# A change to a kernel

A Trainium2 kernel in raw Bass. Each change is traced through the code before it is run; then its result is given, and at the end why.

## The inputs

From the reference program:

~~~python
D_MODEL = 1024
BATCH = 1
SEQ = 512
DEPTH = 2
N_MIXERS = 2
HEAD_DIM_A = 64
DIL_GROUPS = ((128, 1), (512, 4), (2048, 16))
HEADS_PER_GROUP_A = 6
N_HEADS_A = HEADS_PER_GROUP_A * len(DIL_GROUPS)
WIDTH_A = N_HEADS_A * HEAD_DIM_A
N_BUCKETS = 32
T5_MAX_DISTANCE = 1024
N_HEADS_B = 16
QK_NOPE_DIM = 64
QK_ROPE_DIM = 32
V_HEAD_DIM = 64
Q_LORA_RANK = 256
KV_LORA_RANK = 128
WIDTH_B = N_HEADS_B * V_HEAD_DIM
IN_B = Q_LORA_RANK + KV_LORA_RANK + QK_ROPE_DIM + WIDTH_B
ROPE_THETA = 10000.0
Q_BLOCK = 128
DEPTH_A = (DEPTH + N_MIXERS - 1) // N_MIXERS
DEPTH_B = DEPTH // N_MIXERS
DEEPNORM_ALPHA = (2.0 * DEPTH) ** 0.25
DEEPNORM_BETA = (8.0 * DEPTH) ** -0.25
LN_EPS = 1e-5
RMS_EPS = 1e-6
NEG_INF = -1e30
DEPTH_2 = 4
N_MIXERS_2 = 3
N_CONV_LAYERS = (DEPTH_2 + 2) // 3
N_POOL_LAYERS = (DEPTH_2 + 1) // 3
N_ATTN_LAYERS = DEPTH_2 // 3
CONV_WIDTH = 3
POOL_WINDOWS = (2, 4, 8, 16)
N_POOL_GROUPS = len(POOL_WINDOWS)
POOL_GROUP_CH = D_MODEL // N_POOL_GROUPS
def setup_inputs(seed=0):
    out = dict(first_inputs(seed))
    for name, value in second_inputs(seed + 1).items():
        if name != "x":
            out[name + "_2"] = value
    return out
def setup_inputs(seed=0):
    import zlib
    import numpy as np
    out = dict(_drawn_inputs(seed))
    spreads = {}
    factors = {'rel_bias': 8.0,
     'ada_b': 8.0,
     'a_w_in': 3.252,
     'a_w_out': 3.664,
     'b_q_norm': 8.0,
     'b_w_uq': 6.154,
     'b_kv_norm': 8.0,
     'lambda_k1_2': 8.0}
    for name, (base, spread) in spreads.items():
        noise = np.random.default_rng([zlib.crc32(name.encode()), seed]).standard_normal(out[name].shape)
        drawn = base * np.exp(spread * noise) if base else spread * noise
        out[name] = __import__('jax').numpy.asarray(drawn.astype(out[name].dtype))
    for name, factor in factors.items():
        out[name] = (out[name] * factor).astype(out[name].dtype)
    return out
~~~

## The kernel

This version passes the check below. Parts that the changes do not touch are left out, as marked.

~~~python
import math
from contextlib import ExitStack
import numpy as np
import concourse.bass as bass
from concourse import mybir
from concourse.alu_op_type import AluOpType as ALU
ACT = mybir.ActivationFunctionType
AX = mybir.AxisListType
F32 = mybir.dt.float32
F32R = mybir.dt.float32r
P = 128
S = 512
D = 1024
KD = D // P
QB = S // P
GROUPS = ((128, 1), (512, 4), (2048, 16))
NG = len(GROUPS)
# ... lines 18 to 33 left out
FFN_LAYERS = 4
POOLS = (2, 4, 8, 16)
LAMBDA_INIT = 0.8 - 0.6 * math.exp(-0.3 * 2)
A_V_BANKS = (7, 0, 1, 2)
A_GATE_BANKS = (3, 2, 3)
GRP0 = HPG
DOWN_BANKS = (4, 5, 2, 3)
C_OUT_BANKS = (0, 1, 5, 6, 2, 3, 0, 1)
LAST = HC - 1
TPC = 8
CW = TPC * P
RING = 4
WINW = P + 16
WINS = S + (QB - 1) * WINW
POOL_Z_BANKS = (0, 1, 2, 3, 4, 5, 6, 0)
POOL_BANKS = (7, 1, 2, 3, 4, 5, 6, 1)
NJ = HPG // 2
UNITS = 2 * QB
# ... lines 52 to 58 stand in the diff
CH_CONV_IN = 3 * KD
CH_CONV_OUT = KD
CH_POOL = 2
CH_C_IN = HC * 6
CH_C_OUT = KD
CH_UP = 2 * KF
CH_DOWN = 3 * KD
STAGES = [("a_in", CH_A_IN), ("a_out", CH_A_OUT), ("b_lat", CH_B_LAT), ("b_gate", CH_B_GATE),
          ("b_first", 1), ("b_v", 1), ("b_pair", CH_B_PAIR), ("b_out", CH_B_OUT),
          ("conv_in0", CH_CONV_IN), ("conv_out0", CH_CONV_OUT), ("up0", CH_UP), ("down0", CH_DOWN),
          ("pool", CH_POOL), ("up1", CH_UP), ("down1", CH_DOWN),
          ("c_in", CH_C_IN), ("c_out", CH_C_OUT), ("up2", CH_UP), ("down2", CH_DOWN),
          ("conv_in1", CH_CONV_IN), ("conv_out1", CH_CONV_OUT), ("up3", CH_UP), ("down3", CH_DOWN)]
BASE = {}
_n = 0
for _name, _k in STAGES:
    BASE[_name] = _n
    _n += _k
N_USED = _n
N_CHUNKS = -(-(N_USED + RING - 1) // RING) * RING
# ... lines 79 to 113 left out
        self.eng, self.sem, self.base, self.n = eng, sem, 0, 0
# ... lines 115 to 136 left out
def build(nc, stream, ada_w, xT, cols, table, onehot, rope, inv_count, windows, ada_late, out):
# ... lines 138 to 149 left out
    w_hi = sb("w_hi", [P, RING, CW], F32R)
    w_lo = sb("w_lo", [P, RING, CW], F32R)
# ... lines 152 to 154 left out
    w_raw = sb("w_raw", [P, RING, CW])
# ... lines 156 to 176 left out
        def take(name, shape, dt=F32):
            t = sb(name, shape, dt, at=at["n"])
            assert at["n"] + 4 * int(np.prod(shape[1:])) <= arena + ARENA, name
            at["n"] += -(-4 * int(np.prod(shape[1:])) // 32) * 32
            return t
        return take
    take = region()
    h_hi = take("h_hi", [P, KF, S], F32R)
    h_lo = take("h_lo", [P, KF, S], F32R)
    take = region()
# ... lines 187 to 192 left out
    take = region()
# ... lines 194 to 199 left out
    take = region()
# ... lines 201 to 212 left out
    pta_more = sb("pta_more", [P, 2, A_COLS], at=tmp_at)
    take = region(KA * S * 4)
    ma_hi = take("ma_hi", [P, KA, S], F32R)
    ma_lo = sb("ma_lo", [P, KA, S], F32R, at=arena + 4 * (KA * S + 4 * NG * S + 2 * NG * S + 2 * A_COLS + 2 * A_BAND))
    take = region(2 * KD * S * 4)
    cq_hi = take("cq_hi", [P, 2, S], F32R)
    cq_lo = take("cq_lo", [P, 2, S], F32R)
    ck_hi = take("ck_hi", [P, S], F32R)
    ck_lo = take("ck_lo", [P, S], F32R)
    qrope = take("qrope", [P, 2, S])
    qb_hi = take("qb_hi", [P, 2, 2, S], F32R)
    qb_lo = take("qb_lo", [P, 2, 2, S], F32R)
    kb_hi = take("kb_hi", [P, 2, 2, S], F32R)
    kb_lo = take("kb_lo", [P, 2, 2, S], F32R)
    ptb = take("ptb", [P, 3, QB, P])
    pb = sb("pb", [P, 4, S], at=sqx_at)
    vb = sb("vb", [P, QB, WB], at=u_lo_at)
# ... lines 230 to 236 stand in the diff
    qc_hi = take("qc_hi", [P, 2, 2, S], F32R)
    qc_lo = take("qc_lo", [P, 2, 2, S], F32R)
    kc_hi = take("kc_hi", [P, 2, 2, S], F32R)
    kc_lo = take("kc_lo", [P, 2, 2, S], F32R)
    vc = take("vc", [P, QB, 2 * P])
    pc = take("pc", [P, 2, 2, S])
    ptc = take("ptc", [P, 2, QB, P])
    band_c = take("band_c", [P, 2, TOE])
    vt = (take("vt", [P, S]), acc2)
    ps = nc.alloc_psum_tensor("ps", [P, 8, S], F32)
    a_bias_dram = nc.dram_tensor("dilated_bias", [HA, A_BIAS], F32, kind="Internal").ap()
    a_bias_rows = nc.dram_tensor("dilated_bias_rows", [HA, 32, A_BIAS], F32, kind="Internal").ap()
    bias_dram = nc.dram_tensor("bias_scratch", [HC, BIAS_W], F32, kind="Internal").ap()
    bias_rows = nc.dram_tensor("bias_rows", [HC, P, BIAS_W], F32, kind="Internal").ap()
    def sem(name):
        return nc.alloc_semaphore(name)
    landed = [sem(f"chunk_landed{i}") for i in range(RING)]
    hi_ready = sem("chunk_hi_ready")
    lo_ready = sem("chunk_lo_ready")
    chunk_used = sem("chunk_used")
# ... lines 257 to 334 left out
    m_ready = sem("max_ready")
    e_ready = sem("exp_ready")
    p_ready = sem("probs_ready")
    t_done = sem("probs_turned")
    t_evac = sem("probs_turned_evac")
    o_done = sem("pv_done")
    o_evac = sem("pv_evac")
    a_den_inv = sem("dilated_denominators_inverted")
    a_den_spread = sem("dilated_denominators_spread")
    a_normed = sem("dilated_outputs_normed")
    den_inv = sem("pair_denominators_inverted")
    den_spread = sem("pair_denominators_spread")
    o_normed = sem("pair_outputs_normed")
    m_split = sem("mixer_out_split")
    lat_evac = sem("lat_evac")
    k_hi_ready = sem("keys_hi_ready")
    q_read = sem("query_bank_read")
    q_hi_ready = sem("queries_hi_ready")
# ... lines 353 to 358 stand in the diff
    c_spread = sem("head_factor_spread")
    c_half_out = sem("last_head_half_ready")
    c_bank_read = sem("head_projection_read")
    c_v_turned = sem("head_values_turned")
    c_v_out = sem("head_values_ready")
    rsx_made = sem("rs_x_ready")
    out_stored = sem("out_stored")
    def bank(b, n=S, p0=0, p1=P, at=0):
        return ps[p0:p1, b, at:at + n]
    def load_chunk(sp, c, slot):
        sp.dma_start(w_raw[:, slot, :], stream[c]).then_inc(landed[slot], 16)
    def split_hi(act, c0, step=0):
# ... lines 371 to 377 stand in the diff
    def product(o, w, v, start, stop):
        nc.tensor.matmul(o, w[0], v[0], start=start, stop=False)
        nc.tensor.matmul(o, w[0], v[1], start=False, stop=False)
        return nc.tensor.matmul(o, w[1], v[0], start=False, stop=stop)
    def u_parts(k):
        return u_hi[:, k, :], u_lo[:, k, :]
    def m_parts(k):
        return m_hi[:, k, :], m_lo[:, k, :]
    def group(pe, o, c0, step, tiles, before=None, done=None, start=True, stop=True):
        seen = None
        for n, (c, t, parts) in enumerate(tiles):
            if c != seen:
                if t == 0:
                    pe.wait_ge(lo_ready, c0 + c + 1 + step)
                seen = c
            if before:
                before(n)
            last = n == len(tiles) - 1
            mm = product(o, chunk_tiles((c0 + c) % RING, t), parts, start and n == 0, stop and last)
            if last and done is not None:
                mm.then_inc(done, 1)
            elif last or tiles[n + 1][0] != c:
                mm.then_inc(chunk_used, 1)
    def group_high_first(pe, o, c, parts):
        pe.wait_ge(hi_ready, c + 1)
        for k in range(KD):
            for j in range(2):
                nc.tensor.matmul(o, chunk_tiles(c % RING, k)[0], parts(k)[j], start=k == 0 and j == 0, stop=False)
        pe.wait_ge(lo_ready, c + 1)
        for k in range(KD):
            mm = nc.tensor.matmul(o, chunk_tiles(c % RING, k)[1], parts(k)[0], start=False, stop=k == KD - 1)
        mm.then_inc(chunk_used, 1)
# ... lines 410 to 443 left out
        nc.scalar.activation(dst, bank(b), ACT.Sqrt, bias=eps[:, 0:1], scale=1.0 / width).then_inc(dev_ready, 1)
# ... lines 445 to 451 left out
    with nc.Block() as block:
        @block.sync
        def _(sp):
# ... lines 455 to 486 left out
            def four(i):
                for s in range(RING):
                    if not is_first(i):
                        sp.wait_ge(lo_ready, i * RING + s - RING + 1)
                    load_chunk(sp, i * RING + s, s)
# ... lines 492 to 499 left out
            for s in range(RING):
                sp.wait_ge(lo_ready, RING + s + 1)
                load_chunk(sp, 2 * RING + s, s)
# ... lines 503 to 513 left out
            with sp.Fori(8, N_CHUNKS // RING) as i:
# ... lines 515 to 520 left out
        def _(pool):
# ... lines 522 to 528 left out
            def four(i):
                for s in range(RING):
                    pool.wait_ge(hi_ready, i * RING + s + 1)
# ... lines 532 to 535 left out
            rounds(pool, N_CHUNKS // RING, four)
        @block.tensor
        def _(pe):
# ... lines 539 to 550 left out
            def spread_column(b, c0):
                for r in range(QB):
                    mm = pe.matmul(bank(b, P, at=r * P), bass.AP(col, c0 + r, [[32, P], [0, P]]), ident[:, :],
# ... lines 554 to 573 left out
            def opening(c0, squares):
                n.up("u", KD)
                late = 2
                for k in range(KD - late):
                    pe.wait_ge(u_ready, n["u"] - KD + k + 1)
                    for j in range(4):
                        if k == 0:
                            pe.wait_ge(lo_ready, c0 + j + 1)
                        product(bank(j), chunk_tiles((c0 + j) % RING, k), u_parts(k), k == 0, False)
                for j in range(4):
                    for k in range(KD - late, KD):
                        if j == 0:
                            pe.wait_ge(u_ready, n["u"] - KD + k + 1)
                        mm = product(bank(j), chunk_tiles((c0 + j) % RING, k), u_parts(k), False, k == KD - 1)
                    mm.then_inc(chunk_used, 1)
# ... lines 589 to 601 left out
            def first_tile(k):
                pe.wait_ge(u_ready, k + 1)
                for j in range(4):
                    if k == 0:
                        pe.wait_ge(lo_ready, BASE["a_in"] + j + 1)
                    mm = product(bank(j), chunk_tiles((BASE["a_in"] + j) % RING, k), u_parts(k),
                                 k == 0, k == KD - 1)
                    if k == KD - 1:
                        mm.then_inc(chunk_used, 1)
# ... lines 611 to 638 left out
            def a_project(jp, g, which):
# ... lines 640 to 642 left out
                else:
                    pe.wait_ge(bias_copied, 3)
                    if which == 0:
                        group_high_first(pe, bank(a_bank(jp, g, which)), BASE["a_in"] + 2 * g, u_parts)
                        return
                group(pe, bank(a_bank(jp, g, which)), BASE["a_in"] + A_CH * jp + 2 * g + which, 0,
                      [(0, k, u_parts(k)) for k in range(KD)])
            def a_values(jp):
# ... lines 651 to 654 left out
                c0 = BASE["a_in"] + A_CH * jp + 2 * NG
                for k in range(KD):
                    c, at = c0 + k // 2, k % 2 * NG * P
# ... lines 658 to 660 left out
                    for b in range(QB):
                        r = slice(b * P, (b + 1) * P)
                        mm = product(bank(A_V_BANKS[b], NG * P), (u_hi[:, k, r], u_lo[:, k, r]),
                                     (w_hi[:, c % RING, w], w_lo[:, c % RING, w]), k == 0, k == KD - 1)
                        if k == KD - 1 and b < QB - 1:
                            mm.then_inc(v_turned, 1)
                    if k % 2:
                        mm.then_inc(chunk_used, 1)
            def a_gate(jp, g):
# ... lines 670 to 673 left out
                group(pe, bank(A_GATE_BANKS[g]), BASE["a_in"] + A_CH * jp + 2 * NG + QB + g, 0,
                      [(0, k, u_parts(k)) for k in range(KD)])
# ... lines 676 to 716 left out
            def a_pv(j):
# ... lines 718 to 723 left out
                for g in range(NG):
                    for n, k in enumerate(range(QB) if g == 0 else (b,)):
                        at = (k if g == 0 else QB + g - 1) * P
                        for hh in range(2):
                            c = g * P + 64 * hh
                            mm = pe.matmul(ps[64 * hh:64 * hh + 64, 2 + j % 2, g * P:(g + 1) * P],
# ... lines 730 to 732 left out
            def a_spread(jp):
                pe.wait_ge(a_den_inv, jp + 1)
                pe.wait_ge(s_read, 2 * UNITS * (jp + 1))
                for b in range(QB):
                    for hh in range(2):
                        mm = pe.matmul(ps[64 * hh:64 * hh + 64, 5, b * P:(b + 1) * P],
# ... lines 739 to 772 left out
            def a_out_tile(m, k):
# ... lines 774 to 777 left out
                return product(bank(m % 4), chunk_tiles(c % RING, at), (ma_hi[:, k, :], ma_lo[:, k, :]),
                               k == 0, k == KA - 1)
            for k in range(KA):
                pe.wait_ge(m_split, k + 1)
                if k < KA - 1:
                    mm = a_out_tile(0, k)
                    if k == TPC - 1:
                        mm.then_inc(chunk_used, 1)
                    a_out_tile(1, k)
                else:
                    a_out_tile(0, k).then_inc(chunk_used, 1)
                    a_out_tile(1, k).then_inc(grp_done, 1)
            for m in range(2, KD):
                if m >= 4:
                    pe.wait_ge(out_evac, m - 3)
                for k in range(KA):
                    mm = a_out_tile(m, k)
                    if (KA * m + k) % TPC == TPC - 1 and k < KA - 1:
                        mm.then_inc(chunk_used, 1)
                mm.then_inc(chunk_used if m == KD - 1 else grp_done, 1)
                if m == 2:
# ... lines 799 to 805 stand in the diff
                group(pe, bank(5 + g % 2), BASE["b_gate"] + g, 0, [(0, k, u_parts(k)) for k in range(KD)])
# ... lines 807 to 812 stand in the diff
                if p:
                    if hh:
                        pe.wait_ge(k_evac, K0 + p + 1)
                    else:
                        pe.wait_ge(q_read, 2 * p)
                        if p >= 3:
                            pe.wait_ge(o_normed, p - 2)
                    o = bank(7)
                else:
                    pe.wait_ge(gate_ready, G0 + NPAIR - 1 + hh)
                    o = bank(5 + hh)
                group(pe, o, b_chunk(p), 0, [(0, 2 * hh, cq[0]), (0, 2 * hh + 1, cq[1])],
                      done=None if hh else grp_done)
            def b_keys(p):
                if p:
                    pe.wait_ge(q_read, 2 * p + 1)
                group(pe, bank(7), b_chunk(p), 0, [(0, 4, ck)], done=grp_done)
            def b_scores(i):
# ... lines 831 to 837 left out
                k = [t[:, p % 2, hh, :] for t in (kb_hi, kb_lo)]
# ... lines 839 to 846 left out
            def b_pv(i):
# ... lines 848 to 851 left out
                for k in range(QB):
                    for hh in range(2):
                        r = slice(64 * hh, 64 * hh + 64)
                        mm = pe.matmul(ps[r, 2 + p % 2, b * P:(b + 1) * P],
# ... lines 856 to 858 left out
            def b_spread(p):
# ... lines 860 to 863 left out
                for b in range(QB):
                    for hh in range(2):
                        mm = pe.matmul(ps[64 * hh:64 * hh + 64, 7, b * P:(b + 1) * P],
# ... lines 867 to 874 left out
            for j in range(2 * QB):
# ... lines 876 to 878 left out
                slot, w = BASE["b_v"] % RING, slice(half * S, (half + 1) * S)
                product(bank(j % 4), (ck_hi[:, b * P:(b + 1) * P], ck_lo[:, b * P:(b + 1) * P]),
                        (w_hi[:, slot, w], w_lo[:, slot, w]), True,
                        True).then_inc(v_turned if j < 2 * QB - 1 else chunk_used, 1)
# ... lines 883 to 885 left out
            for i in range(NB_BLOCKS):
                p, step = i // 8, i % 8
                if i + 2 < NB_BLOCKS:
                    b_scores(i + 2)
                if p + 1 < NPAIR and step == 2:
# ... lines 891 to 894 left out
                if p + 1 < NPAIR:
                    if step == 0:
                        b_queries(p + 1, 0)
                    if step == 4:
                        b_queries(p + 1, 1)
                if p and step == 6:
# ... lines 901 to 903 left out
            def out8(base, count0, tile_ready, order=tuple(range(KD)), after_third=None):
                for k in order:
                    tile_ready(k)
                    for m in range(2):
                        if k == order[0]:
                            pe.wait_ge(lo_ready, base + m + 1)
                        mm = product(bank(m), chunk_tiles((base + m) % RING, k), m_parts(k), k == order[0], k == order[-1])
                        if k == order[-1]:
                            mm.then_inc(chunk_used, 1)
                for m in range(2, KD):
                    if m >= 4:
                        pe.wait_ge(out_evac, count0 + m - 3)
                    group(pe, bank(m % 4), base + m, 0, [(0, k, m_parts(k)) for k in range(KD)])
# ... lines 917 to 920 left out
            def ffn(layer):
                opening(BASE[f"up{layer}"], True)
                def column(f, at, step):
                    for j in range(2):
                        group(pe, bank(at + j), BASE[f"up{layer}"] + 2 * f + j, step,
                              [(0, k, u_parts(k)) for k in range(KD)])
# ... lines 927 to 934 left out
                def down(it):
                    first = is_first(it)
                    for j in range(4):
# ... lines 938 to 940 left out
                        group(pe, bank(DOWN_BANKS[j]), BASE[f"down{layer}"] + 3 * j, it * 12,
# ... lines 942 to 945 left out
            def conv(which):
                opening(BASE[f"conv_in{which}"], True)
                def in_body(it):
                    first = is_first(it)
                    for c in range(4):
                        if not (first and c < 2):
                            pe.wait_ge(conv_read, which * KD + 4 * it + c - 1)
                        for j in range(3):
                            if first and 3 * c + j < 4:
                                continue
                            group(pe, bank(3 * (c % 2) + j), BASE[f"conv_in{which}"] + 3 * c + j, it * 12,
                                  [(0, k, u_parts(k)) for k in range(KD)])
# ... lines 958 to 963 left out
            def pool_project(g, b):
                slot, w0 = (BASE["pool"] + g // 2) % RING, g % 2 * S
# ... lines 966 to 973 left out
            for k in range(KD):
# ... lines 975 to 977 left out
                if k % 2:
# ... lines 979 to 985 left out
                    if g == 1:
                        mm.then_inc(chunk_used, 1)
            pe.wait_ge(pool_in, 1)
            pool_project(2, QB - 1)
            pool_project(3, QB - 1).then_inc(chunk_used, 1)
# ... lines 991 to 1029 left out
            def c_project(unit):
# ... lines 1031 to 1033 left out
                group(pe, bank(unit % 2), BASE["c_in"] + unit, 0, [(0, k, u_parts(k)) for k in range(KD)])
            def c_values(hd, e):
# ... lines 1036 to 1043 left out
                group(pe, bank(unit % 2 if hd else C_V_BANKS[e]), BASE["c_in"] + unit, 0,
                      [(0, k, u_parts(k)) for k in range(KD)], before=spread if hd and e else None)
# ... lines 1046 to 1084 left out
            def c_out_heads(m, k0, k1):
# ... lines 1086 to 1088 left out
                for k in range(k0, k1):
                    mm = product(bank(C_OUT_BANKS[m]), chunk_tiles((BASE["c_out"] + m) % RING, k), m_parts(k),
                                 k == 0, k == KD - 1)
                if k1 == KD:
                    mm.then_inc(chunk_used, 1)
# ... lines 1094 to 1149 left out
            for m in range(4, KD):
# ... lines 1151 to 1154 left out
                else:
                    group(pe, bank(C_OUT_BANKS[m]), BASE["c_out"] + m, 0, [(0, k, m_parts(k)) for k in range(KD)])
# ... lines 1157 to 1161 left out
        def _(act):
# ... lines 1163 to 1169 left out
            for c in range(1, RING - 1):
                split_hi(act, c)
            begun = set()
            def begin(stage):
                chunk(stage, 0)
                begun.add(stage)
            def chunk(stage, j, step=0):
                if not (stage in begun and j == 0 and is_first(step)):
                    split_hi(act, BASE[stage] + j + RING - 1, step)
# ... lines 1179 to 1207 left out
            def copy_bias(half):
                lo, hi = 2 * S * half, min(A_BIAS, 2 * S * (half + 1))
                act.wait_ge(bias_done, half + 1)
                nc.scalar.activation(bias_sb[0:HA, lo:hi],
                                     ps[0:HA, 4:6, :].rearrange("p a b -> p (a b)")[:, 0:hi - lo],
# ... lines 1213 to 1231 left out
            split_hi(act, BASE["a_in"] + RING)
            act.wait_ge(bias_done, 3)
            nc.scalar.activation(bias_sb[0:HC, A_BIAS_AT:], ps[0:HC, 4:6, :].rearrange("p a b -> p (a b)"),
# ... lines 1235 to 1242 left out
            def a_parts(jp, g, which):
# ... lines 1244 to 1246 left out
                act.wait_ge(chunk_used, BASE["a_in"] + at + 1)
# ... lines 1248 to 1254 left out
            def late_refills(jp, step):
                for _ in range(LATE_REFILLS[jp][step]):
# ... lines 1257 to 1260 left out
            def a_tanh(jp, g):
                at = A_CH * jp + 2 * NG + QB + g
                chunk("a_in", at)
                act.wait_ge(chunk_used, BASE["a_in"] + at + 1)
# ... lines 1265 to 1271 left out
            def a_turned(i):
# ... lines 1273 to 1275 left out
                nc.scalar.activation(pta_slot(i), ps[:, 0:2, :].rearrange("p a b -> p (a b)")[:, 0:A_COLS],
# ... lines 1277 to 1280 left out
            for jp in range(NJ):
# ... lines 1282 to 1289 left out
                for b in range(QB):
                    if b < QB - 1:
                        act.wait_ge(v_turned, (QB - 1) * jp + b + 1)
                    else:
                        act.wait_ge(chunk_used, BASE["a_in"] + A_CH * jp + 2 * NG + QB)
# ... lines 1295 to 1355 left out
            def scaled_parts(layer, which, windows_at=None):
                for t in range(KD):
                    act.wait_ge(x_done, n.up("xd"))
                    g0 = norm_col(layer, which, t)
                    nc.scalar.activation(u_hi[:, t, :], x[:, t, :], ACT.Copy,
                                         scale=par[:, g0:g0 + 1]).then_inc(u_hi_ready, 1)
                    if windows_at is None:
                        x_square_to_add(t)
                    else:
                        x_square(t)
                    if windows_at is not None and t >= windows_at:
                        g = t - windows_at
                        act.wait_ge(win_landed, 16)
                        nc.scalar.activation(win[:, g, :], win_raw[:, g, :], ACT.Copy).then_inc(win_ready, 1)
            layernorm_parts(0, "b_lat", True, None)
            act.dma_start(qrope[:, :, :], rope[:, 0:2, :]).then_inc(rope_landed, 16)
            act.dma_start(krope[:, :, :], rope[:, 2:4, :]).then_inc(rope_landed, 16)
            act.wait_ge(bias_stored, 16)
# ... lines 1374 to 1380 stand in the diff
                act.wait_ge(chunk_used, BASE["b_gate"] + g + 1)
                if g:
                    act.wait_ge(gate_ready, G0 + g)
                nc.scalar.activation(tmp[:, 3, :], bank(5 + g % 2), ACT.Tanh, scale=0.5).then_inc(gate_tanh, 1)
                if g == 1:
                    act_dev(act, n.up("sums"), rs[:, :], QL, eps_rms)
                    act_dev(act, n.up("sums"), rs_x[:, :], KL, eps_rms, 0)
            def b_keys(p):
                act.wait_ge(grp_done, GRP0 + 2 * p + 2)
                for hh in range(2):
                    r = slice(64 * hh, 64 * hh + 64)
                    nc.scalar.activation(kb_hi[r, p % 2, hh, :], ps[r, 7, :], ACT.Copy).then_inc(k_hi_ready, 1)
            def b_query_hi(p, hh):
                act.wait_ge(q_read, 2 * p + hh + 1)
                nc.scalar.activation(qb_hi[:, p % 2, hh, :], tmp[:, hh, :], ACT.Copy).then_inc(q_hi_ready, 1)
            def b_output_hi(p):
                act.wait_ge(o_normed, p + 1)
                nc.scalar.activation(m_hi[:, p, :], tmp[:, 2 + p % 2, :], ACT.Copy).then_inc(mb_hi_ready, 1)
# ... lines 1399 to 1409 left out
            for j in range(2 * QB):
# ... lines 1411 to 1413 left out
                else:
                    act.wait_ge(chunk_used, BASE["b_v"] + 1)
# ... lines 1416 to 1418 left out
            for i in range(NB_BLOCKS):
                p, step = i // 8, i % 8
# ... lines 1421 to 1427 left out
                if p + 1 < NPAIR:
                    if step == 0:
                        chunk("b_pair", p)
                    if step == 1:
                        b_query_hi(p + 1, 0)
                    if step == 2:
                        b_keys(p + 1)
                    if step == 5:
                        b_query_hi(p + 1, 1)
                if p >= 2 and step == 0:
# ... lines 1438 to 1448 left out
            def last_square(used, b):
                act.wait_ge(chunk_used, used)
# ... lines 1451 to 1514 left out
            for q in range(2 * QB):
                if q == 2 * QB - 1:
                    act.wait_ge(chunk_used, BASE["pool"] + 2)
# ... lines 1518 to 1596 left out
            for c in range(N_USED + RING - 1, N_CHUNKS):
                split_hi(act, c)
        @block.vector
        def _(dve):
# ... lines 1601 to 1608 left out
            ch(nc.vector.tensor_scalar(ada_base[:, 1, :], ada_base[:, 1, :], 1.0, None, ALU.add))
            dve.wait_ge(c_silu, 1)
            def ada_rows(t):
# ... lines 1612 to 1617 left out
                for k in range(1, KD - ADA_PE):
                    ins = nc.vector.scalar_tensor_tensor(out=a, in0=ada_ring[:, slot, k, :], scalar=sc[:, k:k + 1], in1=a,
                                                         op0=ALU.mult, op1=ALU.add)
# ... lines 1621 to 1625 left out
            def first_mod(k):
                dve.wait_ge(ada_turned, k + 1)
                pair = mod[:, 0:2 * KD].rearrange("p (c t) -> p c t", c=2)[:, :, k]
                nc.vector.tensor_tensor(pair, bank(7 - k % 2, 2, at=480), ada_base[:, :, k],
                                        ALU.add).then_inc(mod0_ready, 1)
# ... lines 1631 to 1643 left out
            def one_plus(i):
                ch(nc.vector.tensor_scalar(mod[:, 24 * i + 8:24 * i + 16], mod[:, 24 * i + 8:24 * i + 16], 1.0, None,
                                           ALU.add))
            dve.wait_ge(lam_exp, 1)
            ch(nc.vector.tensor_tensor(col[:, 20:21], col[:, 19:20], col[:, 18:19], ALU.subtract))
            ch(nc.vector.tensor_scalar(col[:, 20:21], col[:, 20:21], -LAMBDA_INIT, None, ALU.add))
# ... lines 1650 to 1654 left out
            def late_rows(c):
# ... lines 1656 to 1662 left out
                else:
                    ins = nc.vector.scalar_tensor_tensor(out=a, in0=late_ring[:, slot, :], scalar=sc[:, k:k + 1], in1=a,
                                                         op0=ALU.mult, op1=ALU.add)
# ... lines 1666 to 1669 left out
            def late_mod(r):
                m0 = (16, 24, 32, 40)[r]
                dve.wait_ge(late_turned, r + 1)
                ch(nc.vector.tensor_tensor(mod[:, m0:m0 + KD], bank(5).rearrange("p (m e) -> p m e", m=KD)[:, :, 0], par[:, b0 + m0:b0 + m0 + KD], ALU.add))
# ... lines 1674 to 1686 left out
            def more_rows(jp, step):
                for _ in range(LATE_ROWS[jp][step]):
                    late_rows(n.up("late") - 1)
            def a_gate(jp, g):
                dve.wait_ge(gate_tanh, NG * jp + g + 1)
                nc.vector.scalar_tensor_tensor(out=gga[:, g, :], in0=tmp[:, 3, :], scalar=1.0, in1=bank(A_GATE_BANKS[g]),
                                               op0=ALU.add, op1=ALU.mult).then_inc(gate_ready, 1)
            def a_maxima(i):
# ... lines 1695 to 1705 left out
                nc.vector.tensor_tensor_reduce(pa[:, i % 4, S:A_COLS], bank(6 + hh, 2 * P),
                                               band_a[:, hh, 7 * P:A_BAND], 1.0, -3.0e38,
                                               ALU.add, ALU.max, col[:, top + 1:top + 2]).then_inc(s_read, 1)
                dve.wait_ge(s_done, 4 * (i // 2) + 3 + hh)
                nc.vector.tensor_tensor_reduce(pa[:, i % 4, 0:S], bank(4 + hh), band_a[:, hh, o0:o0 + S], 1.0, -3.0e38,
                                               ALU.add, ALU.max, col[:, top:top + 1]).then_inc(s_read, 1)
# ... lines 1712 to 1714 left out
            def a_outputs(j):
# ... lines 1716 to 1720 left out
                nc.vector.scalar_tensor_tensor(out=ya[:, NG * jp:NG * jp + NG, at],
                                               in0=ps[:, 2 + j % 2, 0:NG * P].rearrange("p (g q) -> p g q", g=NG),
# ... lines 1723 to 1785 left out
            def add_to_sum(m):
                return nc.vector.tensor_tensor(acc[:, :], acc[:, :], x[:, m, :], ALU.add)
            def add_norm_square(layer, m):
                dve.wait_ge(ln_sq_ready, KD * layer + m + 1)
                nc.vector.tensor_tensor(acc2[:, :], acc2[:, :], sq[:, m % 2, :], ALU.add).then_inc(ln_sq_used, 1)
                dve.wait_ge(ln_sq_used, (KD - 2) * layer + m)
            def residual(m, layer, b):
                g0 = 24 * layer + 16 + m
                nc.vector.scalar_tensor_tensor(out=x[:, m, :], in0=bank(b), scalar=mod[:, g0:g0 + 1], in1=x[:, m, :],
                                               op0=ALU.mult, op1=ALU.add).then_inc(out_evac, 1)
# ... lines 1796 to 1798 left out
                elif m == 1:
                    nc.vector.tensor_tensor(acc[:, :], x[:, 0, :], x[:, 1, :], ALU.add).then_inc(acc_ready, 1)
                    residual_scaled(2)
                elif m == 2:
# ... lines 1803 to 1807 left out
                    ch(nc.vector.tensor_tensor(acc[:, :], x[:, 0, :], x[:, 1, :], ALU.add))
# ... lines 1809 to 1824 left out
            def layernorm(layer, nxt_scaled):
# ... lines 1826 to 1839 left out
                for t in range(KD):
# ... lines 1841 to 1847 left out
                    ins = nc.vector.tensor_scalar(x[:, t, :], v, par[:, b0:b0 + 1], None, ALU.add)
# ... lines 1849 to 1859 left out
            def add_square(dst, t, last):
                dve.wait_ge(sq_ready, n.up("sq"))
                nc.vector.tensor_tensor(dst[:, :], dst[:, :], sq[:, t % 2, :], ALU.add).then_inc(sq_used, 1)
# ... lines 1863 to 1871 left out
            def add_x_square(t):
# ... lines 1873 to 1875 left out
                nc.vector.tensor_tensor(acc[:, :], acc[:, :], x_square_tile(t),
                                        ALU.add).then_inc(sq_used, 2 if t == 1 else 1)
# ... lines 1878 to 1895 left out
            for m in range(KD):
                if m == 0:
                    dve.wait_ge(chunk_used, BASE["a_out"] + 2)
                elif m < KD - 1:
                    dve.wait_ge(grp_done, m)
                else:
                    dve.wait_ge(chunk_used, BASE["a_out"] + CH_A_OUT)
                residual(m, 0, m % 4)
            layernorm(0, None)
            c0 = BASE["b_lat"]
            for j in range(3):
                dve.wait_ge(chunk_used, c0 + j + 1)
                ch(nc.vector.tensor_copy(lat[:, j, :], bank(j)))
            ch(nc.vector.tensor_tensor(tmp[:, 0, :], lat[:, 0, :], lat[:, 0, :], ALU.mult))
            ch(nc.vector.tensor_tensor(tmp[:, 1, :], lat[:, 1, :], lat[:, 1, :], ALU.mult))
            nc.vector.tensor_tensor(acc[:, :], tmp[:, 0, :], tmp[:, 1, :], ALU.add).then_inc(acc_ready, 1)
            nc.vector.tensor_tensor(sq[:, 0, :], lat[:, 2, :], lat[:, 2, :], ALU.mult).then_inc(acc_ready, 1)
            def b_gate(g):
                dve.wait_ge(gate_tanh, VE0 + g + 1)
                nc.vector.scalar_tensor_tensor(out=ggb[:, g, :], in0=tmp[:, 3, :], scalar=1.0, in1=bank(5 + g % 2),
                                               op0=ALU.add, op1=ALU.mult).then_inc(gate_ready, 1)
            def normed(hi, lo, src, g0, factor, at):
                for dst in (tmp[:, at, :], hi):
# ... lines 1919 to 1935 stand in the diff
            dve_rs(dve, ch, n.up("dev"), rs[:, :])
            b_gate(2)
            for j in range(2):
                normed(cq_hi[:, j, :], cq_lo[:, j, :], lat[:, j, :], COLS["q_norm"] + j, rs[:, :], j)
            b_gate(3)
            dve_rs(dve, ch, n.up("dev"), rs_x[:, :])
            b_gate(4)
            normed(ck_hi[:, :], ck_lo[:, :], lat[:, 2, :], COLS["kv_norm"], rs_x[:, :], 0)
            nc.vector.memset(col[:, 30:31], 0.0).then_inc(lat_evac, 1)
            for g in range(5, NPAIR):
                b_gate(g)
            def b_query_read(p, hh):
                nc.vector.tensor_tensor(tmp[:, hh, :], bank(7 if p else 5 + hh), qrope[:, hh, :],
                                        ALU.mult).then_inc(q_read, 1)
            def b_query_lo(p, hh):
                dve.wait_ge(q_hi_ready, 2 * p + hh + 1)
                nc.vector.tensor_tensor(qb_lo[:, p % 2, hh, :], tmp[:, hh, :], qb_hi[:, p % 2, hh, :].bitcast(F32),
                                        ALU.subtract).then_inc(q_evac, 1)
            def b_key_lo(p, hh):
                dve.wait_ge(k_hi_ready, 2 * p + hh + 1)
                r = slice(64 * hh, 64 * hh + 64)
                ins = nc.vector.tensor_tensor(kb_lo[r, p % 2, hh, :], ps[r, 7, :], kb_hi[r, p % 2, hh, :].bitcast(F32),
# ... lines 1958 to 1979 left out
            for hh in range(2):
                if hh == 0:
                    dve.wait_ge(grp_done, GRP0 + 1)
                else:
                    dve.wait_ge(chunk_used, b_chunk(0) + 1)
# ... lines 1985 to 1990 left out
            for i in range(NB_BLOCKS):
                p, step = i // 8, i % 8
# ... lines 1993 to 1997 left out
                if step == 0 and p:
                    b_denominators(p - 1)
                if step == 1 and more:
                    dve.wait_ge(grp_done, GRP0 + 2 * (p + 1) + 1)
                    b_query_read(p + 1, 0)
                elif step == 2:
# ... lines 2004 to 2007 left out
                elif step == 3 and more:
                    b_key_lo(p + 1, 0)
                    b_key_lo(p + 1, 1)
                elif step == 4 and p:
                    b_output(p - 1)
                elif step == 5 and more:
                    dve.wait_ge(chunk_used, b_chunk(p + 1) + 1)
                    b_query_read(p + 1, 1)
                elif step == 6 and more:
                    b_query_lo(p + 1, 1)
                if step == 7 and p:
# ... lines 2019 to 2025 left out
            for m in range(KD):
                dve.wait_ge(chunk_used, BASE["b_out"] + m + 1)
                residual(m, 1, m % 4)
            layernorm(1, (0, 0, True))
            def finish(layer, which, nxt):
# ... lines 2031 to 2042 left out
                for t in range(KD):
                    ch.sync()
                    nc.vector.tensor_tensor(x[:, t, :], x[:, t, :], tmp[:, 2 + t % 2, :], ALU.add).then_inc(x_done, 1)
# ... lines 2046 to 2059 left out
            def ffn(layer, nxt):
                rs_of_x()
                def column(fi, at, f, step):
                    c1 = BASE[f"up{layer}"] + 2 * fi + 2 * step
                    dve.wait_ge(chunk_used, c1 + 1)
                    nc.vector.tensor_tensor(tmp[:, f, :], bank(at), rs_x[:, :], ALU.mult).then_inc(g_scaled, 1)
                    dve.wait_ge(chunk_used, c1 + 2)
                    ch(nc.vector.tensor_tensor(tmp[:, 2 + f, :], bank(at + 1), rs_x[:, :], ALU.mult))
                    dve.wait_ge(g_silu, layer * KF + fi + 1 + step)
                    ch(nc.vector.tensor_tensor(tmp[:, 2 + f, :], tmp[:, 2 + f, :], tmp[:, f, :], ALU.mult))
                    parts(h_hi[:, fi + step, :], h_lo[:, fi + step, :], tmp[:, 2 + f, :], h_done)
# ... lines 2071 to 2077 left out
                def down(it):
                    for j in range(4):
                        m = 4 * it + j
                        dve.wait_ge(chunk_used, BASE[f"down{layer}"] + 3 * m + 3)
# ... lines 2082 to 2085 left out
            def conv(which, layer, nxt):
                rs_of_x()
                def in_body(it):
                    for c in range(4):
                        ci = 4 * it + c
                        c1 = BASE[f"conv_in{which}"] + 3 * ci
                        for j in range(3):
                            dve.wait_ge(chunk_used, c1 + j + 1)
# ... lines 2094 to 2099 left out
                        ch(nc.vector.scalar_tensor_tensor(out=cv[:, 2, 1:S], in0=cv[:, 1, 0:S - 1],
                                                          scalar=par[:, bass.ds(w0, 1)], in1=cv[:, 2, 1:S],
                                                          op0=ALU.mult, op1=ALU.add))
                        ch(nc.vector.scalar_tensor_tensor(out=cv[:, 2, 0:S - 1], in0=cv[:, 1, 1:S],
                                                          scalar=par[:, bass.ds(w0 + 16, 1)], in1=cv[:, 2, 0:S - 1],
                                                          op0=ALU.mult, op1=ALU.add))
# ... lines 2106 to 2111 left out
                for m in range(KD):
                    dve.wait_ge(chunk_used, BASE[f"conv_out{which}"] + m + 1)
# ... lines 2114 to 2137 left out
            def c_queries(hd, j):
                unit = 6 * hd + j
                b = unit if hd == 0 else unit % 2
                dve.wait_ge(chunk_used, BASE["c_in"] + unit + 1)
# ... lines 2142 to 2149 left out
            def c_keys(hd, j):
                unit = 6 * hd + 2 + j
                b = unit if hd == 0 else unit % 2
                dve.wait_ge(chunk_used, BASE["c_in"] + unit + 1)
# ... lines 2154 to 2160 left out
            def c_values(hd, e):
                unit = 6 * hd + 4 + e
                dve.wait_ge(chunk_used, BASE["c_in"] + unit + 1)
# ... lines 2164 to 2167 left out
            def c_maxima(hd, b):
                if b == 0:
                    dve.wait_ge(band_c_landed, 16 * (hd + 1))
                for j in range(2):
# ... lines 2172 to 2174 left out
                    nc.vector.tensor_tensor_reduce(pc[:, b % 2, j, :], bank(5 + j), band_c[:, hd % 2, o0:o0 + S], 1.0,
                                                   -3.0e38, ALU.add, ALU.max, col[:, j:j + 1]).then_inc(s_read, 1)
                dve.wait_ge(s_read, R1 + 8 * hd + 2 * b + 2)
                nc.vector.tensor_scalar(col[:, 2:4], col[:, 0:2], -1.0, None, ALU.mult).then_inc(m_ready, 1)
            def c_probs(hd, b):
# ... lines 2180 to 2183 left out
                nc.vector.scalar_tensor_tensor(out=pc[:, b % 2, 0, :], in0=pc[:, b % 2, 1, :],
                                               scalar=col[:, 10:11], in1=pc[:, b % 2, 0, :], op0=ALU.mult,
                                               op1=ALU.add).then_inc(p_ready, 1)
# ... lines 2187 to 2245 left out
            for m in range(KD):
                dve.wait_ge(chunk_used, BASE["c_out"] + m + 1)
# ... lines 2248 to 2272 left out
def _pack(tiles, per_chunk=TPC):
    n = -(-len(tiles) // per_chunk)
    out = np.zeros((n, P, TPC, P), np.float32)
    for i, t in enumerate(tiles):
        out[i // per_chunk, :, i % per_chunk, :] = t
    return out.reshape(n, P, CW)
def _by_columns(w, columns):
    return _tiles(w, [(k, m) for m in columns for k in range(w.shape[0] // P)])
# ... lines 2281 to 2286 left out
    p = np.arange(S)
    return p // P + 4 * (p // 32 % 4) + 16 * (p % 32)
def _constants():
    delta = np.arange(BIAS_W) - (S - 1)
    hot = np.zeros((BIAS_K, A_BIAS_AT + BIAS_W), np.float32)
    hot[_buckets(delta, 128), A_BIAS_AT + np.arange(BIAS_W)] = 1.0
    delta = ((np.arange(31) - 15)[:, None] + 16 * (np.arange(SPAN) - 31)[None, :]).reshape(-1)
    hot[_buckets(delta, 1024), np.arange(A_BIAS)] = 1.0
    for g, (window, dil) in enumerate(GROUPS):
        valid = (delta % dil == 0) & (np.abs(delta) <= window // 2)
        hot[32 + g, :A_BIAS] = np.where(valid, 0.0, -1e30)
    inv_freq = np.float32(10000.0) ** (-np.arange(0, ROPE, 2, dtype=np.float32) / np.float32(ROPE))
    ang = (np.arange(S, dtype=np.float32)[None, :] * inv_freq[:, None]).astype(np.float32)
    c, s = np.cos(ang), np.sin(ang)
    cc, ss = np.concatenate([c, c]), np.concatenate([-s, s])
    rope = np.zeros((P, 4, S), np.float32)
    rope[0:64, 0] = rope[64:128, 1] = 1.0
# ... lines 2304 to 2312 stand in the diff
    windows = np.zeros((P, 4, WINS), np.float32)
    for g, w in enumerate(POOLS):
        for b in range(QB):
            first = max(0, P * b - 8)
            at = S + (b - 1) * WINW if b else 0
            for s in range(first, min(S, P * (b + 1) + 8)):
                lo, hi = max(s - w // 2, 0), min(s + w - 1 - w // 2, S - 1)
                windows[max(lo - P * b, 0):max(hi + 1 - P * b, 0), g, at + s - first] = 1.0
                if 0 <= s - P * b < P:
                    windows[s - P * b, g, at + s - first] -= hi - lo + 1
    return hot, rope, inv, windows
def kernel(**inputs):
    import concourse.bacc as bacc
    from concourse.bass_utils import run_bass_kernel_spmd
    a = {k: np.asarray(v) for k, v in inputs.items()}
    chunks = []
    w = a["a_w_in"][0]
    for jp in range(NJ):
        qk = [j * KA + NJ * g + jp for g in range(NG) for j in range(2)]
        chunks.append(_pack(_by_columns(w, qk)))
        v = np.concatenate([w[:, (2 * KA + NJ * g + jp) * P:(2 * KA + NJ * g + jp + 1) * P] for g in range(NG)], 1)
        packed = np.zeros((QB, P, CW), np.float32)
        for k in range(KD):
            packed[k // 2, :, k % 2 * NG * P:(k % 2 + 1) * NG * P] = v[k * P:(k + 1) * P]
        chunks.append(packed)
        chunks.append(_pack(_by_columns(w, [3 * KA + NJ * g + jp for g in range(NG)])))
    w = a["a_w_out"][0]
    w = np.concatenate([w[(3 * g + jp) * P:(3 * g + jp + 1) * P] for jp in range(3) for g in range(NG)])
    chunks.append(_pack(_by_columns(w, range(KD))))
    w = a["b_w_in"][0]
# ... lines 2343 to 2350 stand in the diff
    def pair_tiles(pair):
        tiles = []
        for hh in range(2):
            w = uq[:, 2 * pair + hh]
            parts = [w, w[:, NOPE:][:, swap]] if hh == 0 else [w[:, NOPE:], w[:, NOPE:][:, swap], w[:, :NOPE]]
            wq = np.concatenate(parts, 1)
            tiles += [wq[:P], wq[P:]]
        tiles.append(np.concatenate([ukv[:, 2 * pair, :NOPE], ukv[:, 2 * pair + 1, :NOPE]], 1))
        return _pack(tiles)
    chunks.append(pair_tiles(0))
    wv = ukv[:, :, NOPE:].reshape(KL, WB)
    chunks.append(_pack([wv[:, m * P:(m + 1) * P] for m in range(KD)]))
    for pair in range(1, NPAIR):
        chunks.append(pair_tiles(pair))
    chunks.append(_pack(_by_columns(a["b_w_out"][0], range(KD))))
    def ffn(i):
        wg, wu, wd = (a[f"ffn_w_{n}_2"][i] for n in ("gate", "up", "down"))
        for f in range(KF):
            chunks.append(_pack(_by_columns(wg, [f]) + _by_columns(wu, [f])))
        for m in range(KD):
            chunks.append(_pack(_by_columns(wd, [m])))
    def conv(j):
        w = a["conv_w_in_2"][j]
        for c in range(KD):
            chunks.append(_pack(_by_columns(w, [c, KD + c, 2 * KD + c])))
        chunks.append(_pack(_by_columns(a["conv_w_out_2"][j], range(KD))))
    conv(0)
    ffn(0)
    chunks.append(_pack([t for g in range(4) for t in _tiles(a["pool_w_2"][0, g], [(k, m) for k in range(2) for m in range(2)])]))
    ffn(1)
    w = a["attn_w_qkv_2"][0]
    for h in range(HC):
        chunks.append(_pack(_by_columns(w, [j * KD + 2 * h + i for j in range(3) for i in range(2)])))
    chunks.append(_pack(_by_columns(a["attn_w_o_2"][0], range(KD))))
# ... lines 2385 to 2387 left out
    stream = np.concatenate(chunks)
    assert stream.shape[0] == N_USED, (stream.shape, N_USED)
    stream = np.concatenate([stream, np.zeros((N_CHUNKS - N_USED, P, CW), np.float32)])
    w = a["ada_w"].reshape(2, KD, P, 3, KD, P)
    ada = w[0, :, :, 0:2].transpose(3, 1, 0, 2, 4).reshape(KD, P, KD, 2 * P)
    late = np.concatenate([w[i, :, :, j].reshape(KD, P, D) for i, j in ((0, 2), (1, 0), (1, 1), (1, 2))])
    col = lambda v: np.asarray(v).reshape(-1, P)
    cols = np.concatenate([col(a[k]) for k in ("c", "ada_b", "ln_g", "ln_b", "norm_g_2", "conv_w_2", "pool_scale_2",
# ... lines 2396 to 2402 left out
    hot, rope, inv, windows = _constants()
    xT = a["x"][0][_token_order()].T.reshape(KD, P, S).transpose(1, 0, 2)
    arrays = {"in_stream": stream, "in_ada": ada, "in_x": xT, "in_cols": cols, "in_table": table, "in_onehot": hot,
              "in_rope": rope, "in_inv": inv, "in_windows": windows, "in_ada_late": late}
# ... lines 2407 to 2414 left out
~~~

## The check

Each version is built for the chip and then run in the instruction-level simulator with its race detector on. The run must end, and the outputs must be finite and agree with the reference within bounds. A version can fail by a data race, a semaphore race, a deadlock, NaN or inf, wrong values, a read of memory that it has not written, or a refusal by the build. The simulator fills memory that was never written with NaN and refuses most reads of bytes that still belong to an earlier tile. The race detector takes semaphore waits and drains, with what follows from them, as order. Queue order serves between TensorE's matmuls and transposes, except in the row-tile case below; on another engine it does not order a compute instruction's write after an earlier compute instruction's read, whatever the distance. It also counts as data races, when nothing orders them, two engines on one PSUM bank and 32-partition quadrant, reads included; two matmuls from different row tiles of one tiling mode into one bank and quadrant; and two Pool instructions in which different Q7 cores both read or both write the same 16 partitions, the cores being counted from each operand's start partition. A wait on an engine's compute instruction covers its earlier compute instructions. Most reads of SBUF or PSUM bytes last written under another tensor's name are refused, padding included.

## Change 1, to the kernel above

~~~diff
--- before.py
+++ after.py
@@ -52,7 +52,7 @@
 A_CH = 13
 CH_A_IN = NJ * A_CH
 CH_A_OUT = 9
-CH_B_LAT = 5
+CH_B_LAT = 4
 CH_B_GATE = HB // 2
 CH_B_PAIR = HB // 2 - 1
 CH_B_OUT = KD
@@ -230,7 +230,7 @@
     take = region()
     lat = take("lat", [P, 3, S])
     krope = take("krope", [P, 2, S])
-    krt = take("krt", [P, 2, S])
+    krt = take("krt", [P, S])
     take = region(KD * S * 4)
     ggb = take("ggb", [P, KD, S])
     take = region(2 * KD * S * 4)
@@ -353,6 +353,8 @@
     mb_hi_ready = sem("latent_outputs_hi_ready")
     grp_done = sem("pair_group_done")
     rope_landed = sem("rope_landed")
+    kr_turned = sem("shared_key_products_ready")
+    kr_summed = sem("shared_key_summed")
     c_sq = sem("head_squares_ready")
     c_sums = sem("head_square_columns")
     c_factor = sem("head_factor_columns")
@@ -371,7 +373,7 @@
         slot = c0 % RING
         act.wait_ge(landed[slot], 16 * (c0 // RING + 1) + step * (16 // RING))
         if c0 >= RING:
-            act.wait_ge(chunk_used, c0 - RING + 1 + step)
+            act.wait_ge(chunk_used, min(c0 - RING + 1, N_USED) + step)
         nc.scalar.activation(w_hi[:, slot, :], w_raw[:, slot, :], ACT.Copy).then_inc(hi_ready, 1)
     def chunk_tiles(slot, t):
         return w_hi[:, slot, t * P:(t + 1) * P], w_lo[:, slot, t * P:(t + 1) * P]
@@ -799,7 +801,6 @@
                     layernorm_first()
             layernorm_sums(0)
             opening(BASE["b_lat"], False)
-            group(pe, bank(4), BASE["b_lat"] + 4, 0, [(0, k, u_parts(k)) for k in range(KD)])
             for g in range(NPAIR):
                 if g >= 2:
                     pe.wait_ge(gate_ready, G0 + g - 1)
@@ -807,6 +808,8 @@
                 if g == 1:
                     pe_sums(pe, n.up("acc"), acc[:, :])
                     pe_sums(pe, n.up("acc"), sq[:, 0, :], 0)
+                    pe.wait_ge(kr_turned, 1)
+                    pe.matmul(bank(4), krope[:, 1, 0:P], krt[:, :], start=True, stop=True).then_inc(kr_summed, 1)
             cq = [(cq_hi[:, k, :], cq_lo[:, k, :]) for k in range(2)]
             ck = (ck_hi[:, :], ck_lo[:, :])
             def b_queries(p, hh):
@@ -1374,7 +1377,7 @@
             for head in range(HC):
                 src = bass.AP(bias_dram.tensor, head * BIAS_W, [[0, P], [1, BIAS_W]])
                 act.dma_start(bias_rows[head], src).then_inc(c_rows, 16)
-            for j in range(5):
+            for j in range(CH_B_LAT):
                 chunk("b_lat", j)
             for g in range(NPAIR):
                 chunk("b_gate", g)
@@ -1919,17 +1922,16 @@
                     ch(nc.vector.scalar_tensor_tensor(out=dst, in0=src, scalar=par[:, g0:g0 + 1], in1=factor,
                                                       op0=ALU.mult, op1=ALU.mult))
                 ch(nc.vector.tensor_tensor(lo, tmp[:, at, :], hi.bitcast(F32), ALU.subtract))
-            dve.wait_ge(chunk_used, c0 + 5)
+            dve.wait_ge(chunk_used, c0 + 4)
             dve.wait_ge(rope_landed, 32)
-            for j in range(2):
-                ch(nc.vector.tensor_tensor(krt[:, j, :], bank(3 + j), krope[:, j, :], ALU.mult))
+            nc.vector.tensor_tensor(krt[:, :], bank(3), krope[:, 0, :], ALU.mult).then_inc(kr_turned, 1)
             b_gate(0)
-            ch(nc.vector.tensor_tensor(krt[:, 0, :], krt[:, 0, :], krt[:, 1, :], ALU.add))
+            dve.wait_ge(kr_summed, 1)
             for hh in range(2):
                 r = slice(64 - 64 * hh, P - 64 * hh)
                 for s in range(2):
-                    ch(nc.vector.tensor_copy(kb_hi[r, s, hh, :], krt[r, 0, :]))
-                    ch(nc.vector.tensor_tensor(kb_lo[r, s, hh, :], krt[r, 0, :], kb_hi[r, s, hh, :].bitcast(F32),
+                    ch(nc.vector.tensor_copy(kb_hi[r, s, hh, :], ps[r, 4, :]))
+                    ch(nc.vector.tensor_tensor(kb_lo[r, s, hh, :], ps[r, 4, :], kb_hi[r, s, hh, :].bitcast(F32),
                                                ALU.subtract))
                 if hh == 0:
                     b_gate(1)
@@ -2304,9 +2306,11 @@
     rope[64:96, 0] = rope[0:32, 1] = cc
     rope[96:128, 0] = rope[32:64, 1] = ss
     rope[:, 0:2] *= np.float32((NOPE + ROPE) ** -0.5)
-    for r in range(0, P, 32):
-        rope[r:r + 32, 2], rope[r:r + 32, 3] = cc, ss
+    for r in range(0, P, 64):
+        rope[r:r + 32, 2], rope[r + 32:r + 64, 2] = cc, ss
     rope = rope[:, :, _token_order()]
+    for m in range(P):
+        rope[[m % 32, 32 + m % 32], 3, m] = 1.0
     t = np.arange(S)
     inv = np.stack([1.0 / (np.minimum(t + w - 1 - w // 2, S - 1) - np.maximum(t - w // 2, 0) + 1) for w in POOLS])
     inv = np.broadcast_to(inv.astype(np.float32)[None], (P, 4, S)).copy()
@@ -2343,8 +2347,8 @@
     r0 = QL + KL
     swap = list(range(16, 32)) + list(range(16))
     kr, ks = w[:, r0:r0 + ROPE], w[:, r0:r0 + ROPE][:, swap]
-    lat = np.concatenate([w[:, :r0], kr, kr, kr, kr, ks, ks, ks, ks], 1)
-    chunks.append(_pack(_by_columns(lat, range(5))))
+    lat = np.concatenate([w[:, :r0], kr, ks, kr, ks], 1)
+    chunks.append(_pack(_by_columns(lat, range(4))))
     gate = w[:, r0 + ROPE:]
     uq, ukv = a["b_w_uq"][0].reshape(QL, HB, NOPE + ROPE), a["b_w_ukv"][0].reshape(KL, HB, 128)
     chunks.append(_pack(_by_columns(gate, range(NPAIR))))
~~~

### Trace

1. Hunks, in order.
- `CH_B_LAT` 5→4: every later `BASE` drops by 1, and so does `N_USED`.
- `krt` goes from [P,2,S] to [P,S].
- New semaphores `kr_turned`, `kr_summed`.
- `split_hi`: the `chunk_used` target becomes `min(c0 - RING + 1, N_USED) + step`.
- PE: the fifth latent group into bank 4 goes; at g == 1 a wait on `kr_turned` and a matmul into bank 4 come in.
- ACT: the latent refill loop runs `CH_B_LAT` times.
- DVE: one `krt` product from bank 3; the kb copies read `ps[r, 4, :]`.
- Host: rope planes 2 and 3, and the latent weight packing.

2. Packing and count. `lat = np.concatenate([w[:, :r0], kr, ks, kr, ks], 1)` has 384 + 128 = 512 columns, so `range(4)` gives 32 tiles and 4 chunks. `CH_B_LAT` is 4, so the stream assert holds. `opening` increments `chunk_used` once for each of four banks, so `c0 + 4` is reached by `opening` alone.

3. Ring slots after the shift by one. Slots are `c % RING` everywhere printed, computed from the moved bases. Printed loop strides are 12 chunks (`it * 12`), a multiple of 4, so a static slot stays right and `step * (16 // RING)` gives 48 per trip, three loads of one slot. Alignment of a base to 4 is not assumed in these lines. The up-loop's stride is left out, but a static slot already demands a multiple of 4 whatever the base.

4. The tail. Up to b_lat: 39 + 9 + 4 = 52; gate 60, b_first 61, b_v 62, b_pair 69, b_out 77, conv_in0 101, conv_out0 109. The rest is four ups of 2·KF, four downs of 24, pool 2, c_in 24 (two column tiles per head out of KD = 8, so HC = 4), c_out 8, conv 32. Total 271 + 8·KF, that is 4q − 1; before it was 4q. `N_CHUNKS` is ceil((4q + 2)/4)·4 = 4q + 4, as before (ceil((4q + 3)/4)·4). The tail loop now covers c = 4q + 2 and 4q + 3. Targets: 4q − 1 = `N_USED`, and 4q, which nothing reaches. `min` clamps the second to 4q − 1, so there is no hang there.

5. Does the clamp leave `w_hi` slot 3 unprotected for c = 4q + 3? The slot last held chunk 4q − 1, a zero chunk that PE never multiplies. Pool still reads it to make the low part. ACT also waits on `landed[slot]`, and the load of 4q + 3 waits `lo_ready` 4q + 3 − 4 + 1 = 4q, which is Pool's completion of chunk 4q − 1. Pool's own `w_lo` write follows `hi_ready`, which follows all PE uses. Ordered.

6. Arithmetic of the new key. Plane 2 has cc on rows 0:32 and 64:96, ss on 32:64 and 96:128. Bank 3 has kr, ks, kr, ks on the same blocks. So `krt` rows 0:32 hold kr·cc and rows 32:64 hold ks·ss. The matmul is lhsT.T @ rhs: out[m] = sum over p of krope[p,1,m]·krt[p]. `rope[[m % 32, 32 + m % 32], 3, m] = 1.0` selects rows m%32 and 32+m%32, giving kr·cc + ks·ss on all four 32-row blocks, which the old sum gave. Is the selector permuted by tokens? It is written after `_token_order()` is applied, so columns 0:128 stay in place. Rows 64:128 of plane 3 are zero because that plane starts as zeros and is no longer given ss. Those weights meet finite `krt` values, so no NaN enters.

7. Operands of the matmul: both F32, K = 128, 128 stationary columns, 512 moving columns, one 2 KiB bank, `start=True`. By the Trainium skill's page on PSUM, the start clears the bank's bits and overwrites, so old contents of bank 4 are irrelevant. Legal.

8. Who writes `krope` and `krt` before PE reads? `krope` comes from an ACT-issued DMA adding 16 to `rope_landed`; the two DMAs make 32. DVE waits 32, then multiplies all of `krt` and increments `kr_turned`; PE waits 1. The DMA is thus ordered before PE through DVE. Both names are written in full over the bytes read.

9. Deadlock across g = 0 and 1? PE does gate 0 (bank 5), gate 1 (bank 6), then the sums on `acc_ready` counts DVE has issued earlier, then `kr_turned`. DVE needs `chunk_used` c0 + 4 and `rope_landed`, both upstream. Then DVE's `b_gate(0)` needs `gate_tanh` VE0 + 1, which ACT gives after `chunk_used` of gate 0. DVE then waits `kr_summed`, and PE needs only `kr_turned`. ACT at g = 1 waits `gate_ready` G0 + 1 from `b_gate(0)`, which sits before the `kr_summed` wait. `b_gate(1)` needs the second tanh, which does not depend on `kr_summed`. PE gate 2 waits G0 + 1. No cycle.

10. Refill lookahead: `chunk("b_lat", 0..3)` splits BASE+3 to BASE+6, waiting for `chunk_used` up to BASE+3; `chunk("b_gate", 0)` splits BASE+7 on BASE+4. PE's gate 0 needs chunk BASE+4, split at j = 1. Continuous.

11. Bank 4 collisions. Could the default bank of `pe_sums(pe, n.up("acc"), acc[:, :])` be 4? Its definition is left out. In the passing version DVE increments `acc_ready` before it reads bank 4 for `krt`, and PE's sums follow only that semaphore as printed, so a sum into bank 4 would have collided there. The other sum goes to bank 0. PE's gates use 5 and 6. DVE reads bank 4 after `kr_summed`, up to just after `b_gate(1)`.

12. Does a later PE write to bank 4 overtake those reads? Gates 2 to 7 stay in 5 and 6. `b_queries(0, hh)` waits `gate_ready` G0 + 7 + hh, set by DVE gates placed after all kb copies, and the value products use `j % 4`. The first scores' lines are left out; they need `qb_lo`, made on DVE later still. Earlier readers of bank 4 preceded the deleted group, and the new write comes later in PE order.

13. DVE neighbours. The `krt` product loses its `ch`, but DVE no longer reads `krt`, so no same-engine read depends on it. The kb_hi copy keeps `ch` before the kb_lo subtraction. That subtraction has one PSUM and one SBUF input, both starting at partition 64 or 0: the Trainium skill's one-PSUM-input limit for VectorE is kept.

14. Space: `krt` shrinks by 2 KiB inside its region, so nothing grows. The semaphore total cannot be formed from the printed lines; two are added.

15. Weighing: no fault is found. The riskiest new access is DVE's reading of bank 4 beside PE's matmul, closed by `dve.wait_ge(kr_summed, 1)` before and the `gate_ready` wait in `b_queries` after. The clamp in `split_hi` covers the extra tail chunk. The forecast is a pass, with the remaining doubt in omitted lines.

Verdict before the run: it passes the check (chance of passing: 88 in 100).

### Result

The version passed the check. It also gave the right result on a Trainium2 chip.

## Why change 1 passed

A near version deadlocked:

~~~text
DeadlockException: Deadlock detected!
simulate(): machine quiescent with 8 timeline(s) still parked — deadlock:
  The program has branches, so an instruction said to be still to come may never run.
  Core 0: ACT is stuck at I-14524 (Activation, kernel.py:377): chunk_used (Sem106) is 447 and must be >= 448. Everything found on this core that adds to it has run; PE I-11879 (Matmult, kernel.py:383) is the last in program order.
  Core 0: SP is stuck at I-18116 (EventSemaphore, just after kernel.py:520): barrier_Pool_Activation_PE_DVE_SP_release (Sem97) is 0 and must be >= 1. PL I-18119 (EventSemaphore) would add 4, but comes 7 instructions after I-494, where PL is stuck.
[cut]
~~~

From that version to this one:

~~~diff
--- before.py
+++ after.py
@@ -374,5 +374,5 @@
         act.wait_ge(landed[slot], 16 * (c0 // RING + 1) + step * (16 // RING))
         if c0 >= RING:
-            act.wait_ge(chunk_used, c0 - RING + 1 + step)
+            act.wait_ge(chunk_used, min(c0 - RING + 1, N_USED) + step)
         nc.scalar.activation(w_hi[:, slot, :], w_raw[:, slot, :], ACT.Copy).then_inc(hi_ready, 1)
     def chunk_tiles(slot, t):
~~~

The riskiest place is the ring tail after `CH_B_LAT = 4`. Every `chunk_used` increment stands for one streamed chunk, so the semaphore ends at `N_USED`. The message shows that end as 447, so the kernel before had 448. Padding rounds both up to the same `N_CHUNKS`: 450 and 451, rounded to fours, give 452.

The loop `for c in range(N_USED + RING - 1, N_CHUNKS)` formerly ran c = 451 alone, with target 451 - 4 + 1 = 448, which was reached. Now it runs 450 and 451, with targets 447 and 448. The second is one above the last increment.

The near version differs only in the unclamped wait. ACT stuck with `chunk_used` "447 and must be >= 448", and everything that adds to it had run, the last being PE I-11879. `min(c0 - RING + 1, N_USED) + step` makes the target 447. Chunk 447, the former tenant of slot 3, is zero padding that PE never multiplies, so no release is missing.

The rule, that a wait above the last increment parks for ever, comes from the code and the message. The new bank 4 handoff holds by `kr_turned` and `kr_summed`.

The trace in hindsight. The forecast was right. Step 4 decided it: 271 + 8·KF with 447 gives KF = 22 and q = 112, so its tail chunks are 450 and 451 and its targets 447 and 448; the message shows the second, 448, above a final count of 447. Step 5 rightly frees slot 3: 451 and 447 share it, and the load of 451 waits for `lo_ready` 448.

Step 11 rested on the left-out body of `pe_sums` and inferred from the passing version only that its bank is not 4; step 12 on left-out score lines; step 3 on the left-out stride of the up loop. Step 14 left the semaphore total open. The pass settles these for the checker, and the stated chip run gave right results.

To carry over. When a change alters the number of streamed chunks in a ring padded to a multiple of its depth, recompute the tail loop's first and last trips and compare each wait's target with the last value that the semaphore reaches.
